# A change to a kernel

A Trainium2 kernel in raw Bass. Each change is traced through the code before it is run; then its result is given, and at the end why.

## The inputs

From the reference program:

~~~python
D_MODEL = 1024
BATCH = 1
SEQ = 256
DEPTH = 2
RMS_EPS = 1e-6
Q_BLOCK = 128
MLA_HEADS = 4
MLA_NOPE = 64
MLA_ROPE = 32
MLA_V = 64
MLA_Q_LORA = 256
MLA_KV_LORA = 128
MLA_WIDTH = MLA_HEADS * MLA_V
ROPE_THETA = 10000.0
GDN_HEADS = 4
GDN_DK = 128
GDN_DV = 128
GDN_CONV = 4
GDN_CHUNK = 64
GDN_WIDTH = GDN_HEADS * GDN_DV
MOBA_HEADS = 4
MOBA_DH = 64
MOBA_BLOCK = 256
MOBA_TOPK = 3
MOBA_WIDTH = MOBA_HEADS * MOBA_DH
T5_BUCKETS = 32
T5_MAX_DIST = 2048
MIX_WIDTH = MLA_WIDTH + GDN_WIDTH + MOBA_WIDTH
IN_SIZES = (
    MLA_Q_LORA, MLA_KV_LORA, MLA_ROPE, MLA_WIDTH,
    GDN_HEADS * GDN_DK, GDN_HEADS * GDN_DK, GDN_WIDTH, GDN_WIDTH,
    GDN_HEADS, GDN_HEADS,
    MOBA_WIDTH, MOBA_WIDTH, MOBA_WIDTH, MOBA_WIDTH,
)
IN_COLS = sum(IN_SIZES)
DEPTH_2 = 4
N_MIXERS = 3
PLE_DIM = 256
D_FF = 2816
EPS = 1e-6
HG_HEADS = 8
HG_DK = D_MODEL // HG_HEADS
HG_DV = D_MODEL // HG_HEADS
HG_CHUNK = 64
ML_HEADS = 4
ML_DQK = D_MODEL // 2 // ML_HEADS
ML_DV = D_MODEL // ML_HEADS
def setup_inputs(seed=0):
    out = dict(first_inputs(seed))
    for name, value in second_inputs(seed + 1).items():
        if name != "x":
            out[name + "_2"] = value
    return out
def setup_inputs(seed=0):
    import zlib
    import numpy as np
    out = dict(_drawn_inputs(seed))
    spreads = {}
    factors = {'norm_w': 3.719,
     'mla_q_norm': 8.0,
     'mla_kv_norm': 8.0,
     'gdn_norm_w': 6.54,
     'hg_lower_bounds_2': 2.766,
     'hg_g_norm_2': 4.325,
     'ml_norm_2': 7.71,
     'sw_q_norm_2': 8.0,
     'sw_k_norm_2': 8.0,
     'sw_sinks_2': 178.112}
    for name, (base, spread) in spreads.items():
        noise = np.random.default_rng([zlib.crc32(name.encode()), seed]).standard_normal(out[name].shape)
        drawn = base * np.exp(spread * noise) if base else spread * noise
        out[name] = __import__('jax').numpy.asarray(drawn.astype(out[name].dtype))
    for name, factor in factors.items():
        out[name] = (out[name] * factor).astype(out[name].dtype)
    return out
~~~

## The kernel

This version passes the check below. Parts that the changes do not touch are left out, as marked.

~~~python
import numpy as np
from contextlib import ExitStack
import concourse.bass as bass
from concourse import mybir
F32 = mybir.dt.float32
F32R = mybir.dt.float32r
ALU = mybir.AluOpType
ACT = mybir.ActivationFunctionType
AX = mybir.AxisListType
P = 128
S = 256
TT = S // P
D = 1024
KD = D // P
# ... lines 15 to 17 left out
NS = 6
# ... lines 19 to 22 left out
AHEAD = NS - 1
EPS = 1e-6
ARENA = 15500
class Signal:
    def __init__(self, k, name):
        self.sem = k.ctx.enter_context(k.nc.semaphore(name))
        self.n = 0
    def up(self):
        self.n += 1
        return self.sem, 1
# ... lines 33 to 35 left out
    def made(self, back=0):
        return self.sem, max(self.n - back, 0)
    def at(self, value):
        return self.sem, value
class Kernel:
    def __init__(self, nc, ctx, n_chunks):
        self.nc, self.ctx = nc, ctx
        self.n_chunks = n_chunks
        self.used = 0
        self.signals = {}
    def sb(self, name, shape, dt=F32):
        return self.ctx.enter_context(self.nc.sbuf_tensor(name, shape, dt))
# ... lines 48 to 56 left out
    def hi(self, act, c, i=0):
        if c >= self.n_chunks:
            return
        s, r = c % NS, c % NR
        act.wait_ge(self.w_loaded[r].sem, 16 * (c // NR + 1) + i * 16 * (TURN // NR))
        if c >= NS:
            act.wait_ge(self.chunk_done.sem, c - NS + 1 + i * TURN)
        act.activation(self.w_hi[:, s, :], self.w_raw[:, r, :], ACT.Copy).then_inc(self.w_hi_ready.sem, 1)
# ... lines 65 to 109 left out
class Arena:
    def __init__(self, buf, size):
        self.buf, self.size = buf, size
        self.clear()
    def clear(self):
        self.at, self.parts = 0, {}
    def __call__(self, name, width):
        if name not in self.parts:
            assert self.at + width <= self.size, (name, self.at + width)
            self.parts[name] = self.buf[:, self.at:self.at + width]
# ... lines 120 to 127 stand in the diff
        k.norms += 1
        self.n = k.norms
        b = 1 - k.cur
        self.b, self.hi, self.lo, self.free = b, k.xh[b], k.xl[b], k.read_until[b]
        self.h0, self.l0 = k("xn_hi_ready").n, k("xn_lo_ready").n
    def split_hi(self, act, m, at):
        if m == 0 and self.free:
            act.wait_ge(*self.k.chunk_done.at(self.free))
        act.wait_ge(*at)
        act.activation(self.hi[:, m, :], self.k.x[:, m, :], ACT.Copy, scale=self.gain[:, m:m + 1])\
           .then_inc(*self.k("xn_hi_ready").up())
    def split_lo(self, dve, m):
        dve.wait_ge(*self.k("xn_hi_ready").at(self.h0 + m + 1))
        dve.scalar_tensor_tensor(out=self.lo[:, m, :], in0=self.k.x[:, m, :], scalar=self.gain[:, m:m + 1],
                                 in1=self.hi[:, m, :], op0=ALU.mult, op1=ALU.subtract)\
# ... lines 143 to 149 stand in the diff
        dve.tensor_tensor(xn[:, 0:4, :], xn[:, 0:4, :], xn[:, 4:8, :], ALU.add).then_inc(*k("square_step").up())
        dve.wait_ge(*k("square_step").made())
        dve.tensor_tensor(xn[:, 0:2, :], xn[:, 0:2, :], xn[:, 2:4, :], ALU.add).then_inc(*k("square_step").up())
# ... lines 153 to 159 stand in the diff
def fold_six(k, dve, n, a, squares, folded):
    step = k("square_step")
    if n == 0:
        dve.wait_ge(*squares)
        dve.tensor_tensor(a[:, 0:2, :], a[:, 0:2, :], a[:, 2:4, :], ALU.add).then_inc(*step.up())
    elif n == 1:
        dve.wait_ge(*squares)
        dve.wait_ge(*step.made())
        dve.tensor_tensor(a[:, 0:2, :], a[:, 0:2, :], a[:, 4:6, :], ALU.add).then_inc(*step.up())
    else:
        dve.wait_ge(*step.made())
# ... lines 171 to 177 stand in the diff
    half = lambda a, j: a[:, 4 * j:4 * j + 4, :]
    @block.scalar
    def _(act):
# ... lines 181 to 187 stand in the diff
    def _(dve):
        if ahead:
            k.lo(dve, late[1][0])
        if adds is not None:
# ... lines 192 to 200 left out
class Inner:
    def __init__(self, k, gain, outer):
        self.k, self.gain = k, gain
        self.squares = k.arena.buf[:, 0:KD * S].rearrange("p (m t) -> p m t", m=KD)
        self.rows = k.arena.buf[:, KD * S:(KD + 1) * S]
        @k.block.vector
        def _(dve):
            dve.tensor_tensor(k.both_gains[:, :], gain, outer, ALU.mult).then_inc(*k("both_gains_ready").up())
# ... lines 209 to 211 left out
    def fold_step(self, dve, n):
        fold_six(self.k, dve, n, self.squares, self.k("inner_square_made").at((4, 6, 6)[n]), "inner_folded")
# ... lines 214 to 222 left out
    def root(self, pool):
        k, step = self.k, self.k("inner_step")
        pool.tensor_tensor(k.inner_col[:, :], k.mean_sq[:, :], k.powers[:, 0:TT], ALU.pow).then_inc(*step.up())
        for a, b, op in ((k.inner_col, k.inner_col, ALU.mult), (k.outer_col, k.inner_sq, ALU.mult),
                         (k.outer_col, k.eps, ALU.add), (k.outer_col, k.powers[:, 0:TT], ALU.pow)):
            pool.wait_ge(*step.made())
            pool.tensor_tensor(k.outer_col[:, :], a[:, :], b[:, :], op).then_inc(*step.up())
        pool.wait_ge(*step.made())
# ... lines 231 to 237 stand in the diff
        mm.then_inc(*k("inner_rows").up())
    def to_x(self, dve):
        k = self.k
        dve.wait_ge(*k("inner_rows").at(1))
        dve.tensor_copy(self.rows, k.ps_sum[:, 0:S]).then_inc(*k("inner_ready").up())
        dve.wait_ge(*k("inner_ready").made())
# ... lines 244 to 254 stand in the diff
            mm = pe.matmul(k.ps_sum[:, tt:tt + 1], k.xn[:, m, tt * P:(tt + 1) * P], k.ones[:, 0:1],
                           start=(m == 0 and tt == 0), stop=(m == tiles[-1]), skip_group_check=True)
# ... lines 257 to 297 stand in the diff
    def tiles(eng, tile, last=None):
        for t in range(3):
            tile(t, 0)
# ... lines 301 to 310 left out
    def _(pe):
# ... lines 312 to 321 left out
        def first():
# ... lines 323 to 338 left out
            for j in range(KD - 2):
                low(j)
# ... lines 341 to 347 stand in the diff
            if t == 1:
                pe.wait_ge(*free[1])
            if t >= 2:
                pe.wait_ge(*hr.at(b0 + t - 1 + STEP * i))
            for n, c in enumerate((at_g(t), at_g(t) + 1)):
                k.wait_chunk(pe, c, i)
                for j in range(KD):
# ... lines 355 to 362 stand in the diff
            down(t - 1, at_g(t) + 2, i)
        tiles(pe, tile, lambda: down(FT - 1, c0 + 3 * FT - 1, 0))
    @block.scalar
    def _(act):
        def tile(t, i):
            g = at_g(t)
# ... lines 369 to 375 stand in the diff
                act.wait_ge(*hr.at(b0 + t - 1 + STEP * i))
            act.activation(k.s[:, t % 2, :], k.ps_gu[t % 2][:, 0:S], ACT.Silu).then_inc(silu.sem, 1)
            if 1 <= t < FT - 1:
                k.hi(act, g + 2 + AHEAD, i)
            act.wait_ge(*hr.at(b0 + t + 1 + STEP * i))
            act.activation(k.h_hi[:, t % 2, :], k.h[:, t % 2, :], ACT.Copy).then_inc(hh.sem, 1)
            if t == FT - 1:
                k.hi(act, g + 2 + AHEAD)
        tiles(act, tile)
    @block.vector
    def _(dve):
# ... lines 387 to 395 stand in the diff
            dve.tensor_tensor(gu, gu, k.rstd[:, :].unsqueeze(1).to_broadcast([P, 2, S]), ALU.mult).then_inc(sc.sem, 1)
            dve.wait_ge(*silu.at(b0 + t + 1 + STEP * i))
# ... lines 398 to 401 left out
            if 1 <= t < FT - 1:
                k.lo(dve, g + 2 + AHEAD, i)
            dve.wait_ge(*hh.at(b0 + t + 1 + STEP * i))
            dve.tensor_tensor(k.h_lo[:, t % 2, :], k.h[:, t % 2, :], k.h_hi[:, t % 2, :], ALU.subtract)\
               .then_inc(hl.sem, 1)
# ... lines 407 to 413 stand in the diff
    k("acc_bank_done").n += KD // 2 - 1
    k.used += 3 * FT
    k.late = ([k.used - 1 + AHEAD], [k.used - 2 + AHEAD, k.used - 1 + AHEAD])
    k.gu_read, k.slot = [hr.made()] * 2, 0
    residual(k, 0.5)
def residual(k, scale):
    xr = k("x_ready")
    before = xr.made()
    def add(dve, j):
# ... lines 423 to 428 left out
        dve.scalar_tensor_tensor(out=k.x[:, 2 * j:2 * j + 2, :], in0=k.ps_acc[:, j, :].rearrange("p (m t) -> p m t", m=2),
                                 scalar=scale, in1=k.x[:, 2 * j:2 * j + 2, :],
                                 op0=ALU.mult, op1=ALU.add).then_inc(xr.sem, 1)
# ... lines 432 to 436 left out
def split_p(k, layer):
    ph, pl = k("p_hi_ready"), k("p_lo_ready")
    @k.block.gpsimd
    def _(pool):
# ... lines 441 to 443 left out
        pool.tensor_copy(k.h_hi[:, 2:4, :], k.p_all[:, layer, :, :]).then_inc(*ph.up())
        pool.wait_ge(*ph.made())
        pool.tensor_tensor(k.h_lo[:, 2:4, :], k.p_all[:, layer, :, :], k.h_hi[:, 2:4, :], ALU.subtract).then_inc(*pl.up())
def ple(k, layer, next_gain):
# ... lines 448 to 455 left out
    free = k.gu_read
    gc = lambda m: c0 + 2 + m
# ... lines 458 to 465 stand in the diff
    def _(pe):
        pe.wait_ge(*pl.made())
# ... lines 468 to 478 left out
            pe.wait_ge(*free[m])
        for j in range(KD):
# ... lines 481 to 494 stand in the diff
            for j in range(KD):
                mm = k.products(pe, out(m), gc(m) % NS, j * P, P,
                                xn_hi[:, j, :], xn_lo[:, j, :], j == 0, j == KD - 1)
            mm.then_inc(k.chunk_done.sem, 1)
    @block.scalar
    def _(act):
# ... lines 501 to 507 stand in the diff
            act.wait_ge(*scaled.at(z0 + m + 1))
            if m >= 2:
                act.wait_ge(*prod.at(r0 + m - 1))
            act.activation(k.s[:, m % 2, :], out(m), ACT.Sigmoid).then_inc(*gate.up())
            if m and nxt:
                nxt.split_hi(act, m - 1, after[m - 1])
                nxt.square(act, m - 1, after[m - 1])
# ... lines 515 to 526 stand in the diff
            dve.tensor_tensor(out(m), out(m), k.rstd[:, :], ALU.mult).then_inc(*scaled.up())
            if m < KD - 1:
                k.lo(dve, c0 + 3 + m + AHEAD)
            if m and nxt:
                nxt.split_lo(dve, m - 1)
            if nxt and m in (5, 7):
                nxt.fold_step(dve, m // 2 - 2)
            dve.wait_ge(*gate.at(g0 + m + 1))
            if m >= 2:
                dve.wait_ge(*after[m - 2])
            dve.tensor_tensor(k.h[:, m % 2, :], k.s[:, m % 2, :], proj(m), ALU.mult).then_inc(*prod.up())
            dve.wait_ge(*prod.at(r0 + m + 1))
# ... lines 539 to 545 stand in the diff
    k.gu_read, k.slot = [gate.at(g0 + KD - 1 + n) for n in range(2)], 0
    if nxt:
        nxt.made()
# ... lines 549 to 553 left out
def setup(nc, ctx, io, n_chunks, n_vec, n_const=1):
# ... lines 555 to 567 left out
    k.xn = k.sb("xn", [P, KD, S])
    k.cur, k.read_until, k.p_read = 1, [0, 0], 0
    k.rstd = k.sb("rstd", [P, S])
    k.rcol = k.sb("rstd_columns", [P, TT])
    k.mean_sq = k.sb("mean_square_columns", [P, TT])
    k.powers = k.sb("powers", [P, 2 * TT])
    k.latent_col = k.sb("latent_columns", [P, 2 * TT])
    k.eps = k.sb("eps", [P, TT])
# ... lines 576 to 582 stand in the diff
    k.ones = k.sb("ones", [P, P])
    k.p_all = k.sb("p_all", [P, 4, 2, S])
    k.t5b = k.p_all[:, :, :, :].rearrange("p a b t -> p (a b) t").rearrange("p (q h) t -> p q h t", q=2)
# ... lines 586 to 599 left out
    k.ps_sum = ctx.enter_context(nc.psum_tensor("ps_sum", [P, 2 * S], F32))
# ... lines 601 to 607 left out
def start(k, io):
# ... lines 609 to 611 left out
    def _(sp):
        k.load(sp, 0)
        sp.dma_start(k.vec[:, :], io["vec"]).then_inc(*k("gains_loaded").up_dma())
        for h in range(2):
            half = slice(h * KD // 2, (h + 1) * KD // 2)
            sp.dma_start(k.x[:, half, :], io["x"][:, half, :]).then_inc(*k(f"x_loaded{h}").up_dma())
# ... lines 618 to 629 left out
    def _(pool):
# ... lines 631 to 634 left out
        pool.memset(k.ones[:, :], 1.0).then_inc(*k("ones_ready").up())
    k.x_at = [k(f"x_loaded{m // 4}").made() for m in range(KD)]
def first_norm(k, gain):
    block = k.block
    t = Norm(k, gain, squares=2)
    at, squares = k.x_at, k("square_made")
    @block.scalar
    def _(act):
        act.wait_ge(*k("gains_loaded").made())
        act.wait_ge(*k("ones_ready").made())
        k.hi(act, 0)
        for m in range(4):
            t.split_hi(act, m, at[m])
        k.hi(act, 1)
        for m in range(4, KD):
            t.split_hi(act, m, at[m])
# ... lines 651 to 657 stand in the diff
    def _(dve):
        k.lo(dve, 0)
        for m in range(3):
# ... lines 661 to 672 left out
CONSTS = {}
# ... lines 674 to 678 left out
    at = sum(p.shape[1] for p in _parts)
# ... lines 680 to 718 left out
def con(k, name, a=0, b=None):
    lo, hi = CONSTS[name]
# ... lines 721 to 723 left out
def project(k, tiles, kt=KD, first=False, scaled=True, with_rstd=False, side=False, again=False, beside=None, before=None, banks=None, later=False, hi_done=False, within=None, alone=0):
    block, made, up = tools(k)
# ... lines 726 to 739 left out
    def reads(engine, eng, split):
        for t, (who, rows, width, work) in enumerate(tiles):
# ... lines 742 to 745 left out
            if t == 0 and with_rstd:
# ... lines 747 to 750 left out
                else:
                    take_rstd(k, eng)
                    eng.wait_ge(*k("rstd_ready").at(k.norms))
# ... lines 754 to 767 left out
            elif engine == "dve" and scaled:
                assert not rows
                eng.tensor_tensor(ps[:, 0:S], ps[:, 0:S], k.rstd[:, :], ALU.mult).then_inc(*sc.up())
# ... lines 771 to 878 left out
def project_rows(k, dst, cols, wide):
    block, made, up = tools(k)
# ... lines 881 to 905 left out
    def _(dve):
# ... lines 907 to 909 left out
        for tt in range(TT):
# ... lines 911 to 913 left out
    if not wide:
        k.gu_taken(b, made("product_read_dve"))
# ... lines 916 to 923 stand in the diff
        self.split_lo(pair)
    def split_hi(self, pair):
        k = self.k
        if not self.at:
            self.b = b = 1 - k.cur
            self.hi, self.lo, self.free = k.xh[b], k.xl[b], k.read_until[b]
        hi, tiles = self.hi, slice(2 * pair, 2 * pair + 2)
        y_at, first = k.y_at[pair], not self.at
        @k.block.scalar
        def _(act):
# ... lines 934 to 936 left out
            act.activation(hi[:, tiles, :], k.xn[:, tiles, :], ACT.Copy).then_inc(*k("xn_hi_ready").up())
        self.at[pair] = k("xn_hi_ready").made(), None
    def split_lo(self, pair):
        k, hi, lo = self.k, self.hi, self.lo
        tiles, hi_at = slice(2 * pair, 2 * pair + 2), self.at[pair][0]
# ... lines 942 to 946 left out
        self.at[pair] = hi_at, k("xn_lo_ready").made()
# ... lines 948 to 959 left out
    def units(self, pe, n):
        k = self.k
        now, self.left = self.left[:n], self.left[n:]
        for t, j in now:
# ... lines 964 to 966 left out
            k.products(pe, self.bank(t), (self.c0 + t) % NS, j * P, P, self.hi[:, j, :], self.lo[:, j, :], first, False)
    def finish(self, pairs):
# ... lines 969 to 971 left out
        k.cur, k.xn_hi, k.xn_lo = self.b, self.hi, self.lo
        pr = k("product_read_dve")
# ... lines 974 to 980 stand in the diff
            for pair in pairs:
                pe.wait_ge(*self.at[pair][0])
                for j in (2 * pair, 2 * pair + 1):
                    for t in range(4):
                        k.with_hi(pe, self.bank(t), (c0 + t) % NS, j * P, P, hi[:, j, :], self.begin(pe, t))
# ... lines 986 to 1014 left out
        def fold(dve, n):
            nxt.fold_step(dve, n)
            if inner:
                inner.fold_step(dve, n)
        @k.block.vector
        def _(dve):
            k.lo_for(dve, c0)
            for t in range(KD):
                dve.wait_ge(*k.chunk_done.at(c0 + t + 1))
                dve.tensor_tensor(k.x[:, t, :], k.x[:, t, :], self.bank(t), ALU.add).then_inc(pr.sem, 1)
                if t:
                    nxt.split_lo(dve, t - 1)
                if 0 < t < KD - 2:
                    k.lo_for(dve, c0 + t)
                if t == 5:
                    fold(dve, 0)
# ... lines 1031 to 1037 stand in the diff
        nxt.made()
        k.inner = inner
        return at[4:]
class Attention:
    def __init__(self, k, n, q, kk, v, scale, bias, gate, y0, slopes=None, sink=None):
        self.k, self.q, self.kk, self.v, self.scale, self.bias = k, q, kk, v, scale, bias
        self.gate, self.y0, self.slopes, self.sink = gate, y0, slopes, sink
        A, H = k.arena, 4
        heads = lambda name, w: A(name, H * w).rearrange("p (h t) -> p h t", h=H)
        self.logit = [heads(f"logit{n % 2}_{tq}", P * (tq + 1)) for tq in range(2)]
        self.pt0, self.pt1 = heads("pt0", S), heads("pt1", P)
        small = A(f"att_columns{n % 2}", 6 * H)
        self.col = lambda what, tq: small[:, (2 * what + tq) * H:(2 * what + tq + 1) * H]
        self.ps = k.ps_acc[:, :, :].rearrange("p (q j) (h t) -> p q (j h) t", q=2, h=2)
        self.scores_at, self.exp_at = [None] * 2, [None] * 2
    def scores(self):
        block, made, up = tools(self.k)
# ... lines 1055 to 1067 left out
    def weights(self):
        block, made, up = tools(self.k)
        for tq in range(2):
# ... lines 1071 to 1074 left out
            def _(dve):
                dve.wait_ge(*self.scores_at[tq])
                dve.wait_ge(*made("transposed"))
                if self.slopes is None:
                    dve.scalar_tensor_tensor(out=L, in0=ps[:, tq, :, 0:K], scalar=self.scale, in1=self.bias(tq),
                                             op0=ALU.mult, op1=ALU.add).then_inc(*up("logits_ready"))
# ... lines 1081 to 1104 left out
    def values(self, fill=((), (), ())):
        k = self.k
        block, made, up = tools(k)
        H = 4
        pt0, pt1 = self.pt0, self.pt1
        for tq in range(2):
# ... lines 1111 to 1113 left out
            def _(dve):
                dve.wait_ge(*self.exp_at[tq])
                if self.sink is not None:
                    dve.tensor_tensor(total, total, es, ALU.add).then_inc(*up("row_sum_ready"))
# ... lines 1118 to 1125 left out
            def _(pe):
                if tq == 0:
                    k.gu_free(pe, 0)
                    k.gu_free(pe, 1)
                    pe.wait_ge(*made("misc_free"))
# ... lines 1131 to 1153 left out
        def _(eng):
# ... lines 1155 to 1158 left out
            else:
                eng.tensor_copy(pt1, misc).then_inc(*up("misc_free"))
# ... lines 1161 to 1186 left out
    block, made, up = tools(k)
# ... lines 1188 to 1219 left out
def first_layer(k, v, out, meanwhile=None, between=None):
    if meanwhile is not None:
        first_norm(k, v[:, 0:8])
    block, made, up = tools(k)
    H, TAPS, G = 4, 4, 8
    buf, ident = k.arena.buf, con(k, "ident")
    at = lambda a, n, w=S: buf[:, a:a + n * w].rearrange("p (m t) -> p m t", m=n)
# ... lines 1227 to 1243 left out
    latent_gain, conv_w, gain, a_log, dt_bias = v[:, 8:11], v[:, 11:59], v[:, 59:60], v[:, 60:64], v[:, 64:68]
# ... lines 1245 to 1267 left out
    def run(*named, later=False, hi_done=False):
# ... lines 1269 to 1280 left out
        def beside(eng, engine, i, read):
# ... lines 1282 to 1285 left out
            if engine == "act":
                eng.wait_ge(*read)
                eng.activation(qkv[:, t, :], raw[:, b, 0:S], ACT.Copy, scale=w(0)).then_inc(tap.sem, 1)
                return
            eng.wait_ge(*tap.at(n))
            for j in range(1, TAPS):
                if j > 1:
                    eng.wait_ge(*cd.made())
                eng.scalar_tensor_tensor(out=qkv[:, t, :], in0=raw[:, b, j:j + S], scalar=w(j), in1=qkv[:, t, :],
                                         op0=ALU.mult, op1=ALU.add).then_inc(*cd.up())
            conv_at[t] = tap_end[b] = cd.made()
        c = k.used
        at = project(k, plain, beside=beside, before=before, banks=[bank(b) for b, _ in named], later=later,
                     hi_done=hi_done)
# ... lines 1300 to 1310 left out
    def conv_silu(first, end):
        last = max((conv_at[t] for t in range(first, end)), key=lambda w: w[1])
        @block.scalar
        def _(act):
            act.wait_ge(*last)
            act.activation(flat(qkv[:, first:end, :]), flat(qkv[:, first:end, :]), ACT.Silu).then_inc(*up("conv_silu_ready"))
# ... lines 1317 to 1336 left out
    def _(act):
        k.hi_for(act, c0)
        act.wait_ge(*made("product_read_dve"))
        act.activation(sq, cq, ACT.Square).then_inc(*up("square_ready"))
        act.preload_act_table_set("natural_log_exp_and_others")
    @block.vector
    def _(dve):
# ... lines 1344 to 1346 left out
        dve.tensor_tensor(misc, k.ps_acc[:, 0, 0:S], k.rstd[:, :], ALU.mult).then_inc(*up("acc_read"))
    run(("g0", 4))
    @block.tensor
    def _(pe):
        pe.wait_ge(*made("square_ready"))
        pe.wait_ge(*made("misc_free"))
# ... lines 1353 to 1367 left out
    def _(dve):
# ... lines 1369 to 1373 left out
        dve.tensor_copy(ba, k.ps_acc[:, 1, 0:S].rearrange("p (t c) -> p t c", t=TT)[:, :, 0:8]).then_inc(*up("acc_read"))
# ... lines 1375 to 1402 left out
    def _(act):
        act.wait_ge(*gate_args)
        act.activation(low, low, ACT.Exp).then_inc(*up("gate_exp"))
# ... lines 1406 to 1408 left out
        act.activation(low, low, ACT.Ln, bias=1.0).then_inc(*up("gate_exp"))
# ... lines 1410 to 1435 left out
    def _(dve):
# ... lines 1437 to 1439 left out
        dve.scalar_tensor_tensor(out=g, in0=aa, scalar=0.0, in1=low, op0=ALU.max, op1=ALU.add).then_inc(*gate_step.up())
        dve.tensor_scalar(beta, beta, 1.0, None, ALU.add).then_inc(*gate_step.up())
# ... lines 1442 to 1490 left out
    def _(dve):
# ... lines 1492 to 1498 left out
        dve.tensor_tensor(qh[64:96, :, :], qh[64:96, :, :], t1[64:96, :, :], ALU.add).then_inc(*up("att_operands"))
# ... lines 1500 to 1521 left out
    def silu_gate(dst, at):
        @block.scalar
        def _(act):
            act.wait_ge(*at)
            act.activation(dst, dst, ACT.Silu).then_inc(*up("gate_ready"))
# ... lines 1527 to 1544 left out
    def _(act):
        act.wait_ge(*made("conv_silu_ready"))
        act.wait_ge(*scored)
        act.activation(sq_k, flat(qkv[:, 4:8, :]), ACT.Square).then_inc(*up("square_ready"))
# ... lines 1549 to 1558 left out
    def _(act):
        act.wait_ge(*made("conv_silu_ready"))
        act.activation(sq_q, flat(qkv[:, 0:4, :]), ACT.Square).then_inc(*up("square_ready"))
# ... lines 1562 to 1565 left out
    for n, (squares, root, a) in enumerate(halves):
# ... lines 1567 to 1577 left out
    def _(act):
        act.wait_ge(*made("y_ready"))
        act.wait_ge(*made("t5_stored"))
        for n, (squares, root, a) in enumerate(halves):
# ... lines 1582 to 1584 left out
        for n, (squares, root, a) in enumerate(halves):
            act.wait_ge(*k("acc_read").made(1 - n))
            act.activation(root, root, ACT.Exp, scale=-0.5).then_inc(*up("rs_step"))
# ... lines 1588 to 1609 left out
    def _(dve):
        dve.wait_ge(*made("gate_columns_ready"))
        dve.tensor_copy(gc, ps_gc[:, 0:G])
        dve.tensor_scalar(ngc, ps_gc[:, 0:G], -1.0, None, ALU.mult).then_inc(*up("misc_free"))
        dve.wait_ge(*made("misc_free"))
# ... lines 1615 to 1619 left out
    def _(act):
# ... lines 1621 to 1623 left out
        act.activation(acc_flat, grow[:, 4 * P:8 * P], ACT.Exp).then_inc(*up("acc_read"))
# ... lines 1625 to 1653 left out
    half = lambda t, g: four(t)[:, 4 * g:4 * g + 4, :]
# ... lines 1655 to 1694 left out
    def _(act):
        act.wait_ge(*z_at)
        act.activation(flat(z), flat(z), ACT.Silu).then_inc(*up("gate_ready"))
# ... lines 1698 to 1719 left out
    def _(dve):
# ... lines 1721 to 1726 left out
        for g in range(2):
            dve.tensor_tensor(half(U, g), eye, half(Lm[0], g), ALU.subtract).then_inc(*ur[g].up())
# ... lines 1729 to 1962 left out
    block, made, _ = tools(k)
# ... lines 1964 to 2011 left out
    at = np.cumsum([0, 256, 128, 32, 256, 512, 512, 512, 512, 4, 4, 256, 256, 256, 256])
# ... lines 2013 to 2025 left out
def columns(v):
# ... lines 2027 to 2034 left out
    block, made, up = tools(k)
# ... lines 2036 to 2066 left out
class Levels:
    def __init__(self, k, g, plain, q, kk, f, f2, at0, at1, rotation):
        self.k, self.rotation = k, rotation
        part = lambda t: t[:, g * CH:(g + 1) * CH]
        self.plain, self.q, self.kk = part(plain), part(q), part(kk)
        self.heads = slice(4 * g, 4 * g + 4)
        self.at0, self.at1 = at0, at1
        self.totals, at = [part(f)], g * CH
        for lv in range(1, LEVELS):
            w = CH >> lv
            self.totals.append(f2[:, at:at + w])
            at += w
        self.f = part(f)
        self.q_at = self.k_at = self.copied = None
        self.operands = [None] * LEVELS
        self.product = {}
# ... lines 2083 to 2092 left out
        up, made = self.k("q_decayed").up, self.k("q_decayed").made
# ... lines 2094 to 2177 left out
        z, zn, at = self.operands[lv]
# ... lines 2179 to 2182 left out
        _, ps, at = self.product[lv]
# ... lines 2184 to 2197 left out
        _, ps, at = self.product["across"]
# ... lines 2199 to 2217 left out
        _, ps, at = self.product["turned"]
# ... lines 2219 to 2229 left out
def hgrn(k, g_norm, lb, out):
    block, made, up = tools(k)
    A = k.arena
# ... lines 2233 to 2276 left out
    def value_rows(c):
        half, j0 = c // 4, c % 4 * 2
# ... lines 2279 to 2478 left out
    block, made, up = tools(k)
# ... lines 2480 to 2490 left out
def mlstm(k, b_if, norm_g, out):
    block, made, up = tools(k)
    A = k.arena
# ... lines 2494 to 2498 left out
    squares = A("squares", KD * S)
# ... lines 2500 to 2510 left out
    step, exp, turned = k("mlstm_gate_step"), k("mlstm_gate_exp"), k("mlstm_gates_turned")
# ... lines 2512 to 2525 left out
    def gate_steps(eng, engine, t, read):
        if engine == "dve":
            if t == 1:
                eng.wait_ge(*turned.at(1))
                eng.tensor_tensor(gates[:, 0:2, :], k.ps_misc[:, 0:S].rearrange("p (t c) -> p t c", t=TT)[:, :, 0:8],
                                  b_if.unsqueeze(1).to_broadcast([P, 2, 8]), ALU.add).then_inc(step.sem, 1)
            if t == 2:
# ... lines 2533 to 2535 left out
                eng.tensor_scalar(view(low), gates[:, 0:2, 4:8], -CAP, None, ALU.mult).then_inc(step.sem, 1)
            if t == 3:
                eng.wait_ge(*step.at(2))
                eng.tensor_scalar(neg, fg, 0.0, None, ALU.min)
                eng.tensor_tensor(low, fg, low, ALU.min).then_inc(step.sem, 1)
        else:
            if t == 3:
                eng.wait_ge(*step.at(1))
                eng.activation(raw, raw, ACT.Tanh, scale=1.0 / CAP).then_inc(exp.sem, 1)
                eng.preload_act_table_set("natural_log_exp_and_others")
            if t == 4:
                eng.wait_ge(*step.at(3))
                eng.activation(low, low, ACT.Exp).then_inc(exp.sem, 1)
                eng.wait_ge(*exp.at(2))
                eng.activation(low, low, ACT.Ln, bias=1.0).then_inc(exp.sem, 1)
    project(k, [("mul", False, P, m(den, 0))] + [("mul", False, P, m(q, h)) for h in range(H)],
            first=True, with_rstd=True, beside=gate_steps, within=turn_gates)
    step.n, exp.n = 3, 3
# ... lines 2554 to 2565 left out
    def _(dve):
        dve.wait_ge(*made("gate_columns_ready"))
        dve.tensor_copy(fc, k.ps_misc[:, 0:8])
        dve.tensor_tensor(rc, k.ps_misc[:, 0:8], ig, ALU.add).then_inc(*up("misc_free"))
    project(k, [("mul", False, P, m(kt, 2))])
    @block.tensor
    def _(pe):
        pe.wait_ge(*made("misc_free"))
# ... lines 2574 to 2609 left out
    def exponentials(act):
        act.wait_ge(*made("decay_args"))
        act.activation(w0, w0, ACT.Exp, scale=-1.0)
        act.activation(w1, w1, ACT.Exp, scale=-1.0)
        act.activation(em, em, ACT.Exp).then_inc(*up("decay_exp"))
        act.preload_act_table(ACT.Sigmoid)
    def value_rows(c, then=None):
        half, j0 = c // 4, c % 4 * 2
# ... lines 2618 to 2623 left out
        def _(pe):
            k.wait_chunk(pe, c0)
            if c == 0:
                pe.wait_ge(*made("misc_free"))
# ... lines 2628 to 2695 left out
        for half in range(2):
# ... lines 2697 to 2703 left out
    def _(act):
# ... lines 2705 to 2708 left out
        for half in range(2):
            act.wait_ge(*k("heads_ready").made(1 - half))
            act.activation(squares[:, half * CH:(half + 1) * CH], k.ps_acc[:, 2 * half:2 * half + 2, :].rearrange("p j c -> p (j c)"),
                           ACT.Square).then_inc(*up("square_ready"))
    @block.vector
    def _(dve):
# ... lines 2715 to 2717 left out
        dve.scalar_tensor_tensor(out=den, in0=den, scalar=EPS, in1=den, op0=ALU.mult, op1=ALU.mult).then_inc(*up("den_step"))
# ... lines 2719 to 2721 left out
    def sums(half):
        @block.tensor
        def _(pe):
            pe.wait_ge(*squares_at[half])
# ... lines 2726 to 2731 left out
    def roots(half):
        d = bank_of(den, half)
        @block.vector
        def _(dve):
            dve.wait_ge(*sum_at_half[half])
# ... lines 2737 to 2740 left out
        def _(act):
            act.wait_ge(*made("head_sums_read"))
            act.activation(d, d, ACT.Ln).then_inc(*up("rs_step"))
            act.wait_ge(*made("rs_step"))
            act.activation(d, d, ACT.Exp, scale=-0.5).then_inc(*up("rs_step"))
# ... lines 2746 to 2765 left out
    def last_sigmoid(pair, at):
        @block.scalar
        def _(act):
            for w in at:
                act.wait_ge(*w)
            act.activation(bank_of(gate, pair), bank_of(gate, pair), ACT.Sigmoid).then_inc(*up("gate_ready"))
# ... lines 2772 to 2812 left out
class Window:
    def __init__(self, k, g, q, kz, v, slopes, sink):
        self.k, self.g, self.q, self.kz, self.v, self.slopes, self.sink = k, g, q, kz, v, slopes, sink
        A = k.arena
        heads = lambda name, w: A(name, 4 * w).rearrange("p (h t) -> p h t", h=4)
        self.logit = [heads(f"logit{g % 2}_{tq}", P * (tq + 1)) for tq in range(2)]
        self.pt0, self.pt1 = heads("pt0", S), heads("pt1", P)
        small = A(f"att_columns{g % 2}", 24)
        self.col = lambda what, tq: small[:, (2 * what + tq) * 4:(2 * what + tq + 1) * 4]
        self.key = lambda h: 2 * (g // 2) + h % 2
        squares = lambda ps: ps.rearrange("p (h t) -> p h t", h=4)
        self.score = [squares(k.ps_acc[:, 0, :]), squares(k.ps_acc[:, 1:3, :].rearrange("p j c -> p (j c)"))]
        self.side = [squares(k.ps_acc[:, 3, :]), squares(k.ps_sum[:, :]), squares(k.ps_misc[:, :])]
        self.scores_at, self.max_at, self.exp_at, self.turn_at = ([None] * 2 for _ in range(4))
        self.turned = [None] * 3
# ... lines 2828 to 2841 left out
    def weights(self, tq, turned):
# ... lines 2843 to 2845 left out
        rm, bias = k("row_max_ready"), con(k, "distance", P if tq == 0 else 0)
# ... lines 2847 to 2875 left out
    def normal(self, tq):
# ... lines 2877 to 2880 left out
        def _(dve):
            dve.wait_ge(*self.exp_at[tq])
            dve.tensor_tensor(total, total, es, ALU.add).then_inc(*rs.up())
# ... lines 2884 to 2935 left out
def swa(k, gains, sinks, out):
    block, made, up = tools(k)
    A = k.arena
# ... lines 2939 to 2956 left out
    def squares(m):
        @block.scalar
        def _(act):
            act.wait_ge(*read[m])
            act.wait_ge(*read[m + 1])
            act.activation(sq[:, m:m + 2, :], q[:, m:m + 2, :], ACT.Square).then_inc(*up("square_ready"))
# ... lines 2963 to 2974 left out
    def logs(m):
        ps, at = sum_at[m]
        scale, bias = (1.0, small) if m == 8 else (1.0 / 64, k.eps[:, 0:1])
        @block.scalar
        def _(act):
# ... lines 2980 to 2982 left out
            act.activation(flat(rs, m), ps, ACT.Ln, scale=scale, bias=bias).then_inc(*up("rs_step"))
        root_at[m] = made("rs_step")
    def roots(m):
        @block.scalar
        def _(act):
            act.wait_ge(*root_at[m])
            act.activation(flat(rs, m), flat(rs, m), ACT.Exp, scale=-0.5).then_inc(*up("rs_step"))
# ... lines 2990 to 3156 left out
    at = out.finish((3,))
# ... lines 3158 to 3191 left out
def build(nc, io, out, n_chunks):
    with ExitStack() as ctx:
# ... lines 3194 to 3196 left out
        at = [0]
# ... lines 3198 to 3203 left out
        gain = lambda layer, n: gains[layer][:, n * KD:(n + 1) * KD]
        bounds, hg_norm, ml, sw = vec(4 * KD), vec(2), vec(8 + KD), vec(18)
        first_layer(k, firsts[0], OutProjection(k, firsts[1][:, 0:8]), lambda: t5_bias(k, io), lambda: lower_bounds(k, bounds))
        inner = Inner(k, final, gain(0, 0))
        first_layer(k, firsts[1], OutProjection(k, k.both_gains, inner))
        load_p(k, io)
        load_masks(k, io)
        for layer in range(4):
# ... lines 3212 to 3218 stand in the diff
            elif layer == 1:
                mlstm(k, ml[:, 0:8], ml[:, 8:8 + KD], o_proj)
            else:
                swa(k, sw[:, 0:2], sw[:, 2:18], o_proj)
            split_p(k, layer)
# ... lines 3224 to 3277 left out
~~~

## The check

Each version is built for the chip and then run in the instruction-level simulator with its race detector on. The run must end, and the outputs must be finite and agree with the reference within bounds. A version can fail by a data race, a semaphore race, a deadlock, NaN or inf, wrong values, a read of memory that it has not written, or a refusal by the build. The simulator fills memory that was never written with NaN and refuses most reads of bytes that still belong to an earlier tile.

## Change 1, to the kernel above

~~~diff
--- before.py
+++ after.py
@@ -120,8 +120,10 @@
             self.at += width
         return self.parts[name]
 class Norm:
-    def __init__(self, k, gain, squares=KD):
-        self.k, self.gain = k, gain
+    def __init__(self, k, gain, squares=KD, columns=True):
+        self.k, self.gain, self.columns = k, gain, columns
+        k.columns += columns
+        k.newest = self
         k("square_made").n += squares
         self.squares = k("square_made").n
         self.tiles = (0,) if squares < KD else (0, 6, 7)
@@ -143,7 +145,8 @@
            .then_inc(*self.k("xn_lo_ready").up())
     def square(self, act, m, at):
         act.wait_ge(*at)
-        act.activation(self.k.xn[:, m, :], self.k.x[:, m, :], ACT.Square).then_inc(self.k("square_made").sem, 1)
+        act.activation(self.k.xn[:, m, :], self.k.x[:, m, :], ACT.Square, scale=D ** -0.5)\
+           .then_inc(self.k("square_made").sem, 1)
     def fold(self, dve):
         k, xn = self.k, self.k.xn
         dve.wait_ge(*k("square_made").at(self.squares))
@@ -153,7 +156,16 @@
         dve.wait_ge(*k("square_step").made())
         dve.tensor_tensor(xn[:, 0, :], xn[:, 0, :], xn[:, 1, :], ALU.add).then_inc(*k("squares_folded").up())
     def fold_step(self, dve, n):
-        fold_six(self.k, dve, n, self.k.xn, self.k("square_made").at(self.squares - KD + (4, 6, 6)[n]), "squares_folded")
+        k, xn, step = self.k, self.k.xn, self.k("square_step")
+        if n < 2 or self.columns:
+            fold_six(k, dve, n, xn, k("square_made").at(self.squares - KD + (4, 6, 6)[n]), "squares_folded")
+        elif n == 2:
+            dve.wait_ge(*k("square_made").at(self.squares))
+            dve.wait_ge(*step.made())
+            dve.tensor_tensor(xn[:, 0:2, :], xn[:, 0:2, :], xn[:, 6:8, :], ALU.add).then_inc(*step.up())
+        else:
+            dve.wait_ge(*step.made())
+            dve.tensor_tensor(xn[:, 0, :], xn[:, 0, :], xn[:, 1, :], ALU.add).then_inc(*k("squares_folded").up())
     def made(self):
         self.k.take(self.b, self.h0, self.l0, 1)
         self.k.summed = self.tiles, self.k("square_made").at(self.squares)
@@ -171,7 +183,7 @@
         dve.tensor_tensor(a[:, 0, :], a[:, 0, :], a[:, 1, :], ALU.add).then_inc(*k(folded).up())
 def norm(k, gain, ahead=False):
     block = k.block
-    t = Norm(k, gain, squares=2)
+    t = Norm(k, gain, squares=2, columns=not ahead)
     adds, at, late = k.adds, k.x_at, k.late
     xn, x = k.xn, k.x
     squares = k("square_made")
@@ -181,7 +193,7 @@
         for m in range(KD):
             t.split_hi(act, m, at[m])
         for j in range(2):
-            act.activation(half(xn, j), half(x, j), ACT.Square).then_inc(squares.sem, 1)
+            act.activation(half(xn, j), half(x, j), ACT.Square, scale=D ** -0.5).then_inc(squares.sem, 1)
         for c in late[0]:
             k.hi(act, c)
     @block.vector
@@ -231,7 +243,7 @@
         return pool.tensor_tensor(k.rcol[:, :], k.outer_col[:, :], k.inner_col[:, :], ALU.mult)
     def turned(self, pe):
         k = self.k
-        pe.wait_ge(*k("rstd_col").at(k.norms))
+        pe.wait_ge(*k("rstd_col").at(k.columns))
         pe.wait_ge(*k("rstd_ready").at(k.norms))
         for tt in range(TT):
             mm = pe.transpose(k.ps_sum[:, tt * P:(tt + 1) * P], k.inner_col[:, tt:tt + 1].to_broadcast([P, P]), k.ident)
@@ -244,11 +256,10 @@
         for m in range(KD):
             dve.scalar_tensor_tensor(out=k.x[:, m, :], in0=k.x[:, m, :], scalar=self.gain[:, m:m + 1], in1=self.rows,
                                      op0=ALU.mult, op1=ALU.mult).then_inc(*k("x_ready").up())
-def sum_squares(k, pe, n=None, summed=None):
-    n = n or k.norms
+def sum_squares(k, pe):
     pe.wait_ge(*k("misc_free").made())
-    tiles, squares = k.summed if summed is None else summed
-    pe.wait_ge(*k("squares_folded").at(n))
+    tiles, squares = k.summed
+    pe.wait_ge(*k("squares_folded").at(k.norms))
     pe.wait_ge(*squares)
     for m in tiles:
         for tt in range(TT):
@@ -257,41 +268,45 @@
     if k.inner:
         mm = k.inner.sum(pe)
     mm.then_inc(k("sum_sq_col").sem, 1)
-def root_in(k, act, n=None):
-    n = n or k.norms
-    act.wait_ge(*k("sum_sq_col").at(n))
+def root_in(k, act):
+    act.wait_ge(*k("sum_sq_col").at(k.columns))
     if k.inner:
         act.activation(k.inner_sq[:, :], k.ps_sum[:, TT:2 * TT], ACT.Copy, scale=1.0 / D)
-    act.activation(k.mean_sq[:, :], k.ps_sum[:, 0:TT], ACT.Identity, scale=1.0 / D, bias=k.eps[:, 0:1])\
+    act.activation(k.mean_sq[:, :], k.ps_sum[:, 0:TT], ACT.Identity, bias=k.eps[:, 0:1])\
        .then_inc(k("mean_sq_col").sem, 1)
-def spread_root(k, n=None):
-    n = n or k.norms
+def spread_root(k):
     @k.block.gpsimd
     def _(pool):
-        pool.wait_ge(k("mean_sq_col").sem, n)
+        pool.wait_ge(k("mean_sq_col").sem, k.columns)
         if k.inner:
             ins = k.inner.root(pool)
         else:
             ins = pool.tensor_tensor(k.rcol[:, :], k.mean_sq[:, :], k.powers[:, 0:TT], ALU.pow)
         ins.then_inc(k("rstd_col").sem, 1)
-def rstd_rows(k, pe, n=None):
-    n = n or k.norms
-    pe.wait_ge(*k("rstd_col").at(n))
-    if n == 1:
+def rstd_rows(k, pe):
+    pe.wait_ge(*k("rstd_col").at(k.columns))
+    if k.norms == 1:
         pe.wait_ge(*k("constants_loaded").made())
     for tt in range(TT):
         mm = pe.transpose(k.ps_sum[:, tt * P:(tt + 1) * P], k.rcol[:, tt:tt + 1].to_broadcast([P, P]), k.ident)
     mm.then_inc(k("rstd_rows").sem, 1)
-def take_rstd(k, dve, n=None):
-    n = n or k.norms
-    dve.wait_ge(*k("rstd_rows").at(n))
+def take_rstd(k, dve):
+    dve.wait_ge(*k("rstd_rows").at(k.columns))
     dve.tensor_copy(k.rstd[:, :], k.ps_sum[:, 0:S]).then_inc(k("rstd_ready").sem, 1)
+def sum_everywhere(k, pe, n):
+    pe.wait_ge(*k("misc_free").made())
+    pe.wait_ge(*k("squares_folded").at(n))
+    pe.matmul(k.ps_sum[:, 0:S], k.ones[:, :], k.xn[:, 0, :], start=True, stop=True).then_inc(*k("mean_sq_rows").up())
+def root_everywhere(k, dve, at):
+    dve.wait_ge(*at)
+    dve.tensor_scalar(k.rstd[:, :], k.ps_sum[:, 0:S], EPS, -0.5, ALU.add, ALU.mult).then_inc(k("rstd_ready").sem, 1)
 def ffn(k):
     block = k.block
     c0 = k.used
     silu, hr, hh, hl, sc = k("silu_ready"), k("h_ready"), k("h_hi_ready"), k("h_lo_ready"), k("gu_scaled")
     b0 = silu.n
     free, hi_at, lo_at = k.gu_read, k.xn_hi_at, k.xn_lo_at
+    newest, inner = k.newest, k.inner
     LOOPS = (FT - 6) // STEP
     def at_g(t):
         return c0 if t == 0 else c0 + 3 * t - 1
@@ -341,7 +356,8 @@
             high(KD - 1)
             low(KD - 2)
             low(KD - 1)
-            sum_squares(k, pe)
+            if inner:
+                sum_squares(k, pe)
         def tile(t, i):
             if t == 0:
                 return first()
@@ -355,8 +371,10 @@
                     mm = k.products(pe, k.ps_gu[t % 2][:, n * S:(n + 1) * S], c % NS, j * P, P,
                                     k.xn_hi[:, j, :], k.xn_lo[:, j, :], False, j == KD - 1,
                                     start=(n == 0 and j == 0))
-                    if t == 1 and n == 0 and j == (KD - 1 if k.inner else 4):
+                    if t == 1 and n == 0 and j == KD - 1 and inner:
                         rstd_rows(k, pe)
+                    if t == 1 and n == 0 and j == 4 and not inner:
+                        sum_everywhere(k, pe, k.norms)
                 mm.then_inc(k.chunk_done.sem, 1)
                 if t == 2 and n == 0 and k.inner:
                     k.inner.turned(pe)
@@ -369,7 +387,8 @@
             k.hi(act, g + AHEAD, i)
             if t == 0:
                 act.preload_act_table(ACT.Silu)
-                root_in(k, act)
+                if inner:
+                    root_in(k, act)
             k.hi(act, g + 1 + AHEAD, i)
             act.wait_ge(*sc.at(b0 + t + 1 + STEP * i))
             if t >= 2:
@@ -387,9 +406,15 @@
         def tile(t, i):
             g = at_g(t)
             k.lo(dve, g + AHEAD, i)
+            if t == 0 and not inner:
+                newest.fold_step(dve, 2)
             k.lo(dve, g + 1 + AHEAD, i)
             if t == 0:
-                take_rstd(k, dve)
+                if inner:
+                    take_rstd(k, dve)
+                else:
+                    newest.fold_step(dve, 3)
+                    root_everywhere(k, dve, k("mean_sq_rows").made())
                 dve.wait_ge(*k("rstd_ready").at(k.norms))
             dve.wait_ge(k.chunk_done.sem, g + 2 + i * TURN)
             gu = k.ps_gu[t % 2][:, :].rearrange("p (n t) -> p n t", n=2)
@@ -407,7 +432,8 @@
             if t == 2 and k.inner:
                 k.inner.to_x(dve)
         tiles(dve, tile)
-    spread_root(k)
+    if inner:
+        spread_root(k)
     k.inner = None
     for s in (silu, hr, hh, hl, sc):
         s.n += FT
@@ -458,8 +484,8 @@
     p_hi, p_lo = k.h_hi[:, 2:4, :], k.h_lo[:, 2:4, :]
     out = lambda m: (k.ps_gu[0], k.ps_gu[1], k.ps_misc)[m % 3][:, 0:S]
     proj = lambda m: k.ps_acc[:, m // 2, (m % 2) * S:(m % 2 + 1) * S]
-    n, summed = k.norms, k.summed
-    nxt = None if next_gain is None else Norm(k, next_gain)
+    n = k.norms
+    nxt = None if next_gain is None else Norm(k, next_gain, columns=False)
     xr.n += KD
     after = [xr.at(x0 + m + 1) for m in range(KD)]
     @block.tensor
@@ -481,14 +507,13 @@
             pe.wait_ge(*hi_at[j])
             for m in range(2):
                 k.with_hi(pe, out(m), gc(m) % NS, j * P, P, xn_hi[:, j, :], j == 0)
-        sum_squares(k, pe, n, summed)
         for j in range(KD):
             pe.wait_ge(*lo_at[j])
             for m in range(2):
                 mm = k.with_lo(pe, out(m), gc(m) % NS, j * P, P, xn_lo[:, j, :], j == KD - 1)
                 if j == KD - 1:
                     mm.then_inc(k.chunk_done.sem, 1)
-        rstd_rows(k, pe, n)
+        sum_everywhere(k, pe, n)
         for m in range(2, KD):
             k.wait_chunk(pe, gc(m))
             pe.wait_ge(*(gate.at(g0 + m - 2) if m > 2 else k("misc_free").made()))
@@ -501,7 +526,6 @@
         act.preload_act_table(ACT.Sigmoid)
         for j in range(3):
             k.hi(act, c0 + j + AHEAD)
-        root_in(k, act, n)
         for m in range(KD):
             if m < KD - 1:
                 k.hi(act, c0 + 3 + m + AHEAD)
@@ -515,12 +539,11 @@
         if nxt:
             nxt.split_hi(act, KD - 1, after[KD - 1])
             nxt.square(act, KD - 1, after[KD - 1])
-    spread_root(k, n)
     @block.vector
     def _(dve):
         for j in range(3):
             k.lo(dve, c0 + j + AHEAD)
-        take_rstd(k, dve, n)
+        root_everywhere(k, dve, k("mean_sq_rows").made())
         dve.wait_ge(*k("rstd_ready").at(n))
         for m in range(KD):
             dve.wait_ge(*k.chunk_done.at(gc(m) + 1))
@@ -539,7 +562,6 @@
             dve.tensor_tensor(k.x[:, m, :], k.x[:, m, :], k.h[:, m % 2, :], ALU.add).then_inc(xr.sem, 1)
         if nxt:
             nxt.split_lo(dve, KD - 1)
-            nxt.fold_step(dve, 2)
     k.x_at = after
     k.used += 2 + KD
     k.p_read = c0 + 2
@@ -576,7 +598,7 @@
     k.inner_sq, k.inner_col, k.outer_col = (k.sb(n, [P, TT]) for n in ("inner_square_columns", "inner_columns", "outer_columns"))
     k.both_gains = k.sb("both_gains", [P, KD])
     k.inner = None
-    k.norms = 0
+    k.norms = k.columns = 0
     k.s = k.sb("silu", [P, 2, S])
     k.h = k.sb("h", [P, 2, S])
     k.vec = k.sb("vec", [P, n_vec])
@@ -651,7 +673,7 @@
         k.hi(act, 2)
         for j in range(2):
             half = slice(4 * j, 4 * j + 4)
-            act.activation(k.xn[:, half, :], k.x[:, half, :], ACT.Square).then_inc(squares.sem, 1)
+            act.activation(k.xn[:, half, :], k.x[:, half, :], ACT.Square, scale=D ** -0.5).then_inc(squares.sem, 1)
         for c in range(3, AHEAD):
             k.hi(act, c)
     @block.vector
@@ -916,8 +938,8 @@
         k.slot = 1 - b
     k.used += n
 class OutProjection:
-    def __init__(self, k, next_gain, inner=None):
-        self.k, self.next_gain, self.inner = k, next_gain, inner
+    def __init__(self, k, next_gain, inner=None, columns=True):
+        self.k, self.next_gain, self.inner, self.columns = k, next_gain, inner, columns
         self.at, self.begun, self.banks, self.left, self.c0 = {}, set(), None, [], None
     def split(self, pair):
         self.split_hi(pair)
@@ -974,7 +996,7 @@
         x0 = pr.n
         at = [pr.at(x0 + m + 1) for m in range(KD)]
         pr.n += KD
-        nxt, inner = Norm(k, self.next_gain), self.inner
+        nxt, inner = Norm(k, self.next_gain, columns=self.columns), self.inner
         hi, lo = self.hi, self.lo
         @k.block.tensor
         def _(pe):
@@ -1031,7 +1053,8 @@
             k.lo_for(dve, c0 + KD - 2)
             fold(dve, 1)
             nxt.split_lo(dve, KD - 1)
-            fold(dve, 2)
+            if nxt.columns:
+                fold(dve, 2)
             k.lo_for(dve, c0 + KD - 1)
         k.used += KD
         k.x_at = at
@@ -3212,7 +3235,7 @@
             ffn(k)
             norm(k, gain(layer, 1))
             k.arena.clear()
-            o_proj = OutProjection(k, gain(layer, 2))
+            o_proj = OutProjection(k, gain(layer, 2), columns=False)
             if layer % 3 == 0:
                 j = layer // 3
                 hgrn(k, hg_norm[:, j:j + 1], k.lb if layer else None, o_proj)
~~~

### Trace

1. Hunks in order.
 - `Norm.__init__`: new `columns` flag, counter `k.columns`, `k.newest`.
 - `Norm.square`: ACT Square into `xn` gains `scale=D ** -0.5`.
 - `Norm.fold_step`: for `columns=False`, step 2 also adds `xn[6:8]`, and step 3 does the last add. Semaphores `square_step`, `squares_folded`.
 - `norm`: `columns=not ahead`, and scaled squares.
 - `turned`: waits `rstd_col` at `k.columns`.
 - `sum_squares`, `root_in`, `spread_root`, `rstd_rows`, `take_rstd`: lose `n`, and all but `sum_squares` count by `k.columns`; `mean_sq` loses `1.0 / D`.
 - New `sum_everywhere` (PE, `ones` by `xn[:, 0, :]` into `ps_sum[:, 0:S]`, `mean_sq_rows`) and `root_everywhere` (DVE, `ps_sum` to `rstd`, `rstd_ready`).
 - `ffn`: column path only with `inner`; otherwise the new pair, and fold steps 2 and 3 at t=0.
 - `ple`: new pair in place of the column path; `nxt` has `columns=False`; its fold step 2 is removed.
 - `setup`: `k.columns = 0`. `first_norm`: scaled squares.
 - `OutProjection`: `columns` parameter and conditional `fold(dve, 2)`; the layer loop passes `columns=False`.

2. Square scale. ACTIVATE computes func(scale * in + bias), so Square with scale 1024^-0.5 = 1/32 gives x*x/1024. Summing 1024 of them gives the mean square. Is the factor applied twice? The column path now has `ACT.Identity, bias=k.eps[:, 0:1]` with no scale, so once. The inner column keeps `ACT.Copy, scale=1.0 / D` on its own squares in `k.arena.buf`, not on `xn`. The printed square writers in `square`, `norm` and `first_norm` all have the scale. Closed.

3. Fold arithmetic with eight separate squares. Step 0 waits for four squares and makes xn[0:2] += xn[2:4]. Step 1 waits for six and makes xn[0:2] += xn[4:6]. With `columns=False`, step 2 waits `square_made` at `self.squares` (all eight) plus the previous `square_step`, then adds xn[6:8]. Step 3 waits that step, adds xn[1] to xn[0] and raises `squares_folded`. All eight tiles reach xn[0] once. With `columns=True` step 2 remains `fold_six`, and tiles 0, 6 and 7 go to `sum_squares`.

4. Is `squares_folded` raised exactly once per norm? `OutProjection` with columns calls `fold(dve, 2)`; without columns it stops after step 1, and the following `ffn` executes `newest.fold_step(dve, 2)` and `(dve, 3)`. In `ple`, `nxt` gets steps 0 and 1 at m=5 and m=7 through `m // 2 - 2` = 0, 1, and the later ffn does the rest. `norm(..., ahead=True)` has `squares=2` and uses the full `fold`; `ple` adds no fold step for it. An ahead norm followed by a non-inner ffn would double count, but the printed layer loop has `ffn(k)` then `norm(k, gain(layer, 1))`; the remaining calls around it are left out. The visible design is ahead norm to `ple`. No printed line shows double counting.

5. Column counters. Every Norm with `columns=True` adds one to `k.columns`, and `sum_squares`, `root_in`, `spread_root`, `rstd_rows` and `take_rstd` each add one to their semaphores. For example, if columns=False norms take `k.norms` from 4 to 7 and `k.columns` stays 4, the next column norm has norms 8 and columns 5, and `sum_sq_col` waits at 5, its fifth increment. `rstd_ready` is incremented by either route, so `.at(k.norms)` stays right. The inner ffn follows `OutProjection(k, k.both_gains, inner)` with the default `columns=True`, so `turned` at `k.columns` matches.

6. Can the ffn deadlock at t=0? DVE does `k.lo(g + AHEAD)`, fold step 2, `k.lo(g + 1 + AHEAD)`, fold step 3, then waits for `mean_sq_rows`. With NS=6 and AHEAD=5 the second split, chunk c0+6, reuses chunk c0's slot. PE finishes c0 in `first()`, which no longer calls `sum_squares` without inner, so it does not need the fold. PE then emits `sum_everywhere` in t=1, n=0, after j=4; its fold wait is met by DVE without waiting for t=1. Chunk c0+2 needed by PE at t=1 was split earlier under AHEAD=5. The PE block is traced before the DVE block, so `k("mean_sq_rows").made()` names this increment. There is no cycle.

7. Can the ple deadlock? `n = k.norms` is taken before `nxt` exists, so `sum_everywhere(k, pe, n)` waits for the ahead norm's fold. PE issues it after chunks m=0 and 1, which do not need `rstd`. DVE splits three chunks ahead, then waits. As `sum_everywhere` is called in the tensor block, its count precedes DVE's `made()`. No cycle.

8. Memory hazards. The sum reads `xn[0]`. The next norm's squares in ple overwrite it only after x is updated: `nxt.square` waits `after[m]`, raised by DVE after `rstd` was made from that matmul. Thus the read is finished first. `ps_sum` is one bank: 2*S*4 = 2048 bytes. The DVE read waits `mean_sq_rows`, attached to the matmul itself, so no PE/DVE collision arises from the new pair. `start=True` overwrites all 256 addressed columns, so has_written state from an earlier use cannot enter. The matmul does not share the open groups' `ps_gu` tensors.

9. Operands. `ones` is [128,128] and `xn[:, 0, :]` is [128,256], both F32 storage. Output [128,256] fits one bank. The all-ones stationary operand gives each output partition the full sum over partitions. `ones_ready` was awaited by ACT in `first_norm`, long before this path. VectorE may read PSUM and write SBUF. The names and shapes are legal as printed.

10. What does `root_everywhere` calculate? The line is `dve.tensor_scalar(k.rstd[:, :], k.ps_sum[:, 0:S], EPS, -0.5, ALU.add, ALU.mult)`. The existing `dve.tensor_scalar(ngc, ps_gc[:, 0:G], -1.0, None, ALU.mult)` fixes the argument order: scalar1, scalar2, op0, op1. The result is (mean + EPS) * -0.5. The replaced column path used `k.powers` with `ALU.pow`, giving a reciprocal root. For a mean square of 1 the result is -0.5 instead of 1; for 4 it is -2 instead of 0.5. Does something later take the root? No: this instruction itself raises `rstd_ready`, and ffn next does `dve.tensor_tensor(gu, gu, k.rstd[:, :]..., ALU.mult)`, while ple does `dve.tensor_tensor(out(m), out(m), k.rstd[:, :], ALU.mult)`. The wrong factor goes straight into the gate and up products and the sigmoid argument.

11. Size and reach of the error. Every ffn without inner and every ple in the four layers takes it. With sign reversed, Silu's gate is evaluated at the wrong side, and the residual update is materially different. Could it overflow? A factor proportional to mean square makes the ffn update grow as a high power of x. Growth to inf is possible if x becomes large, but the mixer norms keep the correct column path, ple's sigmoid is bounded, and the tensor magnitudes cannot be derived here. Finite wrong output is the more supported end.

12. Weighing: counters, waits, folds and bank use close. The certain fault on every schedule is `ALU.mult` where the reciprocal root needs a power. The run is forecast to finish and disagree with the reference, with inf or NaN a lesser possibility. The rest of the change is complete and coherent rather than a stub.

Verdict before the run: it gives wrong values (chance of passing: 2 in 100).

### Result

The version produced NaN or inf.

~~~text
NonfiniteError: h has 16048 nonfinite elements, 48.974609375%
~~~

## Trying a fix

Step 10 found the fault: `root_everywhere` ends in `ALU.mult`, so `rstd` is (mean + EPS) * -0.5. The message's 16048 nonfinite elements of `h`, 48.97 percent, fit the growth that step 11 left open: each ffn scales by the mean square. The repair has to supply the power -0.5.

~~~diff
--- before.py
+++ after.py
@@ -300,5 +300,5 @@
 def root_everywhere(k, dve, at):
     dve.wait_ge(*at)
-    dve.tensor_scalar(k.rstd[:, :], k.ps_sum[:, 0:S], EPS, -0.5, ALU.add, ALU.mult).then_inc(k("rstd_ready").sem, 1)
+    dve.tensor_scalar(k.rstd[:, :], k.ps_sum[:, 0:S], EPS, -0.5, ALU.add, ALU.pow).then_inc(k("rstd_ready").sem, 1)
 def ffn(k):
     block = k.block
~~~

With `ALU.add` then `ALU.pow` the one instruction gives (mean + EPS) ** -0.5, which is what the column path gave through `k.powers`. Operands, waits and counts stay as they are. The remaining risks are that the build or simulator refuses `ALU.pow` on the vector engine, since the printed uses are on gpsimd, and that the NaN hid a second fault in the fold steps or the left-out lines. Both look smaller than the certain fault. Chance of passing: 86 in 100.

The patched version was refused by the build.

~~~text
DOES NOT COMPILE: (TensorScalarPtr: I-10569)Source Kernel "kernel:"File "kernel.py",line 302 [INTERNAL_ERROR] [NCC_IXCG864] ISA check failed
 6# 0x0000555E3DA6C59B in bin/walrus_driver
[cut]
~~~

### A second try, on top of the first

The first cause stands as arithmetic, but its patch fell short: the build refused it before any run. The message, cut at its end, names line 302 and a `TensorScalarPtr` that fails the ISA check. Counted from the diff, line 302 is the `dve.tensor_scalar` of `root_everywhere`, and only its second operation changed, from `ALU.mult` to `ALU.pow`. So VectorE likely cannot take that power here. Every other printed `ALU.pow` is a `pool.tensor_tensor` with `k.powers` in SBUF. GpSimd cannot read `ps_sum`, so the repair needs two steps: VectorE adds `EPS` while copying `ps_sum` to `rstd`, and GpSimd raises `rstd` to the power and gives `rstd_ready`. Both callers, `ffn` and `ple`, need the GpSimd step, outside their vector blocks.

~~~diff
--- before.py
+++ after.py
@@ -300,5 +300,11 @@
 def root_everywhere(k, dve, at):
     dve.wait_ge(*at)
-    dve.tensor_scalar(k.rstd[:, :], k.ps_sum[:, 0:S], EPS, -0.5, ALU.add, ALU.pow).then_inc(k("rstd_ready").sem, 1)
+    dve.tensor_scalar(k.rstd[:, :], k.ps_sum[:, 0:S], EPS, None, ALU.add).then_inc(*k("mean_sq_read").up())
+def power_everywhere(k):
+    @k.block.gpsimd
+    def _(pool):
+        pool.wait_ge(*k("mean_sq_read").made())
+        pool.tensor_tensor(k.rstd[:, :], k.rstd[:, :], k.powers[:, 0:1].to_broadcast([P, S]), ALU.pow)\
+            .then_inc(k("rstd_ready").sem, 1)
 def ffn(k):
     block = k.block
@@ -435,4 +441,6 @@
     if inner:
         spread_root(k)
+    else:
+        power_everywhere(k)
     k.inner = None
     for s in (silu, hr, hh, hl, sc):
@@ -563,4 +571,5 @@
         if nxt:
             nxt.split_lo(dve, KD - 1)
+    power_everywhere(k)
     k.x_at = after
     k.used += 2 + KD
~~~

The power now has the engine, instruction and exponent tensor of the column path. GpSimd waits for the VectorE write, and both callers already wait for `rstd_ready` before reading `rstd`, so the in-place step is ordered and its count unchanged. The GpSimd step stands outside the loops, where `spread_root` stood. New risks are one more semaphore, the stride-0 exponent over 256 columns, and a fault behind the NaN that no run has yet cleared. Chance of passing: 84 in 100.

The patched version passed the check.

The pass confirms that the power was the missing part and that GpSimd takes it with a broadcast exponent; the patched version was not run on a chip. The patch cures the fault and keeps the row path, at the price of a handoff from VectorE to GpSimd. Try 1's "each ffn scales by the mean square" is too wide: an `ffn` with `inner` keeps the column path. In `ple`, `spread_root` stood before the vector block, not after it.

## Why change 1 failed

The norm needs (ms + eps)^(-0.5). The rule comes from the code: the column path raised `mean_sq` with `ALU.pow` and `k.powers` on GpSimd, and that protected these products before the change. Without it `rstd` grows as x², `gu` as x³, and Silu(gate) times up as about x⁶ where the gate is large and positive. A chip would calculate the same wrong factor (not run). The second rule is the build's: it refused add-then-`ALU.pow` in this VectorE instruction.

The trace in hindsight. Step 10 found the cause. Step 11 chose the wrong end, and step 12 and the verdict repeated it: step 11 wrote that the update grows "as a high power of x", then set overflow aside because "the mixer norms keep the correct column path" and "ple's sigmoid is bounded". Neither limits the FFN. Its gate and up are both multiplied by `k.rstd` and then by each other, and the result goes into the residual `k.x` by `residual(k, 0.5)`. The mixer's norm does not shrink that residual.

Composing the degree would have shown the danger: with size r and constants ignored, one such FFN gives r⁶ and two give r³⁶, so r = 12 already passes 3.4e38. The true r and the constants were not calculated, so this does not prove overflow, but so steep a degree was reason to rank NaN or inf above finite wrong values. The steps on counters, folds and waits are not contradicted: the patched version leaves `sum_everywhere` and the fold calls alone, and it passed.

To carry over. When a change replaces a normalising factor, work out the degree in x of what replaces it and carry it through gate times up and the residual over the layers, before choosing between finite wrong values and overflow. When the repair moves an operation to another engine, look first for a printed use of it on that engine.
